# A change to a kernel

A Trainium2 kernel in raw Bass. Each change is traced through the code before it is run; then its result is given, and at the end why.

## The inputs

From the reference program:

~~~python
D_MODEL = 2048
BATCH = 1
SEQ = 256
DEPTH = 1
DEC_BATCH = 8
DEC_SEQ = 4
PAST_LEN = 2048
PAGE_SIZE = 128
N_MEM = 256
D_MIX = D_MODEL
D_A = D_MIX // 4
D_B = D_MIX // 4
D_C = D_MIX // 2
CONV_A_WIDTH = 31
S5_GROUP = 16
S5_GROUPS = D_B // S5_GROUP
S5_STATE = 64
SSD_HEAD_DIM = 64
SSD_HEADS = D_C // SSD_HEAD_DIM
SSD_GROUPS = 2
SSD_HPG = SSD_HEADS // SSD_GROUPS
SSD_STATE = 128
SSD_CONV_WIDTH = 4
SSD_CHUNK = 128
D_XBC = D_C + 2 * SSD_GROUPS * SSD_STATE
D_IN = 2 * D_A + D_B + D_C + D_XBC + SSD_HEADS
IN_SPLITS = (D_A, 2 * D_A, 2 * D_A + D_B, 2 * D_A + D_B + D_C, 2 * D_A + D_B + D_C + D_XBC)
XA_HEADS = 4
XA_HEAD_DIM = D_MODEL // XA_HEADS
D_FF = 5504
FFN_CONV_WIDTH = 3
EPS = 1e-6
kernel_name = "hymba_style_conv_s5_ssd_hybrid_step"
~~~

The reference program's inputs, by name, type and shape:

~~~text
x_prompt: float32 [1, 256, 2048]
x_sample: float32 [8, 4, 2048]
mem_prompt: float32 [1, 256, 2048]
cache_mem_k: float32 [1, 8, 256, 4, 512]
cache_mem_v: float32 [1, 8, 256, 4, 512]
state_conv_a: float32 [1, 8, 30, 512]
state_s5_re: float32 [1, 8, 32, 64]
state_s5_im: float32 [1, 8, 32, 64]
state_conv_c: float32 [1, 8, 3, 1536]
state_ssd: float32 [1, 8, 16, 64, 128]
state_ffn_conv: float32 [1, 8, 2, 5504]
norm_mix_w: float32 [1, 2048]
w_in: float32 [1, 2048, 4112]
conv_a_w: float32 [1, 31, 512]
conv_a_b: float32 [1, 512]
ln_a_w: float32 [1, 512]
ln_a_b: float32 [1, 512]
s5_lam_re: float32 [1, 32, 64]
s5_lam_im: float32 [1, 32, 64]
s5_log_dt: float32 [1, 32]
s5_b_re: float32 [1, 32, 64, 16]
s5_b_im: float32 [1, 32, 64, 16]
s5_c_re: float32 [1, 32, 16, 64]
s5_c_im: float32 [1, 32, 16, 64]
s5_d: float32 [1, 512]
s5_glu_w: float32 [1, 512, 512]
s5_glu_b: float32 [1, 512]
conv_c_w: float32 [1, 4, 1536]
conv_c_b: float32 [1, 1536]
ssd_dt_bias: float32 [1, 16]
ssd_a_log: float32 [1, 16]
ssd_d: float32 [1, 16]
ssd_norm_w: float32 [1, 1024]
w_out: float32 [1, 2048, 2048]
norm_xa_w: float32 [1, 2048]
norm_mem_w: float32 [1, 2048]
xa_wq: float32 [1, 2048, 2048]
xa_wk: float32 [1, 2048, 2048]
xa_wv: float32 [1, 2048, 2048]
xa_wo: float32 [1, 2048, 2048]
norm_ffn_w: float32 [1, 2048]
ffn_w_gate: float32 [1, 2048, 5504]
ffn_w_up: float32 [1, 2048, 5504]
ffn_conv_w: float32 [1, 3, 5504]
ffn_conv_b: float32 [1, 5504]
ffn_w_down: float32 [1, 5504, 2048]
final_norm_w: float32 [2048]
~~~

## The kernel

This version passes the check below. Parts that the changes do not touch are left out, as marked.

~~~python
import math
from contextlib import ExitStack
import concourse.bass as bass
from concourse import mybir
F32 = mybir.dt.float32
F32R = mybir.dt.float32r
ALU = mybir.AluOpType
ACT = mybir.ActivationFunctionType
AX = mybir.AxisListType
P = 128
D = 2048
KT = D // P
NP, NB, NL = 256, 8, 4
NS = NB * NL
T = NP + NS
GW = 512
GM = GW // P
SLABS = 8
D_IN = 4112
WA = 31
HA = WA - 1
UP = HA + NP
US = HA + NL
WC, HC = 4, 3
XP = HC + NP
XS = HC + NL
SG, SP_ = 32, 64
SJ = SG * SP_ // P
NH, HP, NST = 16, 64, 128
# ... lines 30 to 35 left out
EPS = 1e-6
# ... lines 37 to 42 left out
GROUP_DT = 8 * GW
SERIES = {
    "act_setup": (("s5_exp", 2), ("s5_sin", 2), ("dt_act", 5), ("s5_bus", 4), ("mem_sq", 2), ("mem_s", 1),
# ... lines 46 to 51 left out
    "dve_setup": (("s5_arg", 2), ("theta", 1), ("bc_padded", 4), ("dt_read", 1), ("dt_dve", 3),
                  ("dt_rows", 1), ("mem_v", 2), ("u_done", 8), ("conv_a", 4), ("conv_c_taps", 12)),
# ... lines 54 to 62 left out
    before = 0
# ... lines 64 to 69 left out
    def step(self, ins):
        ins.then_inc(self.sem, 1)
        self.n = self.n + 1
# ... lines 73 to 77 left out
def hymba_step(nc, I, O):
    ctx = ExitStack()
    sems = {}
    def S(name):
        name = PLACE.get(name, (name, 0))[0]
        if name not in sems:
            sems[name] = ctx.enter_context(nc.semaphore(name))
        return sems[name]
    def at(name, count):
        return S(name), count + PLACE.get(name, (name, 0))[1]
    def alloc(stack, name, shape, dt=F32):
        return stack.enter_context(nc.sbuf_tensor(name, shape, dt))
    with ctx:
# ... lines 91 to 108 left out
        msum = sb("msum", [P, 6])
# ... lines 110 to 119 left out
        mtok = alloc(lev, "mtok", [P, MT, D])
        xbr = alloc(lev, "xbr", [P, 12, XP + NB * XS])
# ... lines 122 to 126 left out
        xtok = alloc(lev, "xtok", [P, 3, D])
# ... lines 128 to 144 left out
        vtok = sb("vtok", [P, MT, D])
# ... lines 146 to 159 left out
        wdt = alloc(mixers, "wdt", [P, KT, NH])
# ... lines 161 to 168 left out
        srow = alloc(lev, "srow", [P, 2, P])
        harow = alloc(lev, "harow", [120, 2, 512])
        hcrow = alloc(lev, "hcrow", [NB * HC, 1536])
        brow = alloc(lev, "brow", [P, 2, SJ, 16])
        crow = alloc(lev, "crow", [P, 2, 4, SP_])
# ... lines 174 to 183 left out
        s0s = alloc(lev, "s0s", [P, 2, P])
        bT = alloc(lev, "bT", [P, 2, 4, P])
        cT = alloc(lev, "cT", [P, 2, 4, P])
        up = alloc(lev, "up", [P, 4, UP + NB * US])
# ... lines 188 to 190 left out
        new_c = hri[:, 1, :, :].rearrange("p a b -> p (a b)")[:, 0:12 * NB * HC]
# ... lines 192 to 214 left out
        kv = alloc(lev, "kv", [P, 2, MT, D])
# ... lines 216 to 236 left out
        spad = alloc(lev, "spad", [P, 4, NB, NL + 2])
# ... lines 238 to 245 left out
        B = [ctx.enter_context(nc.psum_tensor(f"bank{i}", [P, 512], F32)) for i in range(8)]
        def v3(ap, n):
            return ap.rearrange("p (a b) -> p a b", b=n)
        def vsplit(ap, n):
            return ap.rearrange("p (a b) -> p a b", a=n)
        def up_sample(t):
            return v3(up[:, t, UP:UP + NB * US], US)
        def xbr_sample(t):
            return v3(xbr[:, t, XP:XP + NB * XS], XS)
        NA = 8 * 8
        NKV = 8 * 8
        NS_B = NA + NKV
        G_OUT, G_Q, G_O, G_FF = 0, 4, 8, 12
        FPAIRS = FF // GW
        FTAIL = (FF - FPAIRS * GW) // P
# ... lines 261 to 267 stand in the diff
            return rows_of(w)[s][:, :, bass.ds(c0, width)] if not isinstance(c0, int) \
                else rows_of(w)[s][:, :, c0:c0 + width]
        def slab_dst(slot, width):
            return raw[:, slot, 0:2 * width].rearrange("p (k n) -> p k n", k=2)
        def wait_raw(eng, fill, slot):
            eng.wait_ge(*at(f"raw_loaded{slot}", 16 * (fill + 1)))
        def wait_used_A(eng, sl):
            if sl < 0:
                return
            if sl < NA:
                g, r = divmod(sl, 8)
                eng.wait_ge(*at("in_slab" if r < 7 else "in_acc", 7 * g + r + 1 if r < 7 else 4 * (g + 1)))
            else:
                g, r = divmod(sl - NA, 8)
# ... lines 282 to 293 left out
        def loop(eng, n, body):
            body(0)
            with eng.Fori(1, n) as i:
                body(i)
        STORES = dict(st_kv=16, st_conv_a=2, st_conv_c=6, st_conv_a_old=1, st_s5=4, st_ssd_p=1,
                      st_ssd0=4, st_ssd1=4, st_ffn=4, st_y0=6, st_y1=6)
        block = ctx.enter_context(nc.Block())
        @block.sync
        def _(sp):
# ... lines 303 to 317 stand in the diff
                          .then_inc(S("mem_loaded"), 16)
            for g in range(8):
                w = I["xa_wk"][0] if g < 4 else I["xa_wv"][0]
                for s in range(8):
                    sl = NA + 8 * g + s
                    wait_used_A(sp, sl - 4)
                    sp.dma_start(slab_dst(sl % 4, GW), slab_src(w, s, (g % 4) * GW, GW))\
                      .then_inc(S(f"raw_loaded{sl % 4}"), 16)
            def split_group(w, g, c0, width=GW):
                for s in range(8):
                    if isinstance(g, int) and g == 0 and s < 4:
                        wait_used_A(sp, NS_B + s - 4)
                    else:
                        sp.wait_ge(*at("w_lo", 8 * g + (s - 3)))
                    sp.dma_start(slab_dst(s % 4, width), slab_src(w, s, c0, width))\
                      .then_inc(S(f"raw_loaded{s % 4}"), 16)
            def four_groups(w, g0):
                loop(sp, 4, lambda i: split_group(w, g0 + i, i * GW))
            k_rows = I["cache_mem_k"][0].rearrange("b (t p) h d -> b p t (h d)", p=P)
            v_rows = I["cache_mem_v"][0].rearrange("b (t p) h d -> b p t (h d)", p=P)
            four_groups(I["w_out"][0], G_OUT)
            sp.wait_ge(*at("cat_c", 8))
            for i in range(2):
                sp.wait_ge(*at(f"st_ssd{i}", 16 * 4))
            for b in range(2):
                sp.dma_start(kv[:, b % 2, :, :], k_rows[b]).then_inc(S(f"kv_loaded{b % 2}"), 16)
            four_groups(I["xa_wq"][0], G_Q)
            for b in range(2, NB):
                sp.wait_ge(*at("kc_t", 8 * (b - 1)))
                sp.dma_start(kv[:, b % 2, :, :], k_rows[b]).then_inc(S(f"kv_loaded{b % 2}"), 16)
            for b in range(NB):
                if b < 2:
                    sp.wait_ge(*at("kc_t", 8 * (NB - 1 + b)))
                else:
                    sp.wait_ge(*at("v_lo", XH * (b - 1)))
                sp.dma_start(kv[:, b % 2, :, :], v_rows[b]).then_inc(S(f"kv_loaded{b % 2}"), 16)
            four_groups(I["xa_wo"][0], G_O)
            def gate_up(i):
                split_group(I["ffn_w_gate"][0], G_FF + 2 * i, i * GW)
                split_group(I["ffn_w_up"][0], G_FF + 1 + 2 * i, i * GW)
            loop(sp, FPAIRS, gate_up)
            split_group(I["ffn_w_gate"][0], G_FF + 2 * FPAIRS, FPAIRS * GW, FTAIL * P)
            split_group(I["ffn_w_up"][0], G_FF + 1 + 2 * FPAIRS, FPAIRS * GW, FTAIL * P)
            wd = I["ffn_w_down"][0].rearrange("(f p) n -> f p n", p=P)
            for half in range(2):
                c0 = half * DG * P
                def down(f, j):
                    sp.wait_ge(*at("w_lo", NB_DOWN + half * FT + f - 3))
                    slot = (NB_DOWN + half * FT + j) % 4
                    src = wd[f, :, c0:c0 + DG * P] if isinstance(f, int) \
                        else wd[bass.ds(f, 1), :, c0:c0 + DG * P].rearrange("a p n -> p (a n)")
                    sp.dma_start(raw[:, slot, :], src).then_inc(S(f"raw_loaded{slot}"), 16)
# ... lines 370 to 372 left out
                loop(sp, FT // 4, four)
                for j in range(FT % 4):
                    down(FT - FT % 4 + j, j)
            for name, n in STORES.items():
                sp.wait_ge(*at(name, 16 * n))
        @block.gpsimd
        def _(pool):
# ... lines 380 to 392 left out
            vneg = v3(negs[:, :], NL)
            me.step(pool.affine_select(out=vneg, in_=vneg, compare_op=ALU.is_ge, fill=-1e30,
                                       base=0, pattern=[[NL, NB], [1, NL]], channel_multiplier=-1))
# ... lines 396 to 399 left out
            me.step(pool.memset(segmask[:, NP:T:NL], 0.0))
            me.sync()
            me.step(pool.affine_select(out=vneg, in_=vneg, compare_op=ALU.is_ge, fill=-1e30,
                                       base=0, pattern=[[-NL, NB], [0, NL]], channel_multiplier=1))
# ... lines 404 to 418 left out
            for h in range(XH):
                rows_h = bmask[NS * h:NS * (h + 1), :]
                me.link(pool.affine_select(out=rows_h, in_=rows_h, compare_op=ALU.is_ge, fill=0.0,
                                           base=0, pattern=[[-NL, NB]], channel_multiplier=1))
                me.link(pool.affine_select(out=rows_h, in_=rows_h, compare_op=ALU.is_ge, fill=0.0,
                                           base=NL - 1, pattern=[[NL, NB]], channel_multiplier=-1))
# ... lines 425 to 434 left out
            for i in range(2):
                last = hsr[:, i, :, :].rearrange("p j (b l) -> p b j l", l=NL)[:, :, :, NL - 1]
                pool.tensor_copy(s0s[:, i, :].rearrange("p (b j) -> p b j", j=SJ), last).then_inc(S("s5_fin"), 1)
            me.link(pool.memset(sqt[:, :], 0.0))
            for j in range(YT):
# ... lines 440 to 449 left out
                last = eb[:, P:P + NS].rearrange("p (b l) -> p b l", l=NL)[:, :, NL - 1]
# ... lines 451 to 453 left out
            for j in range(YT):
                pool.wait_ge(*at("gated", j + 1))
                dst = ssq if j < 4 else sqt
                me.link(pool.tensor_tensor(hbuf[:, 1, :], zs[:, j, :], zs[:, j, :], ALU.mult))
                q = pool.tensor_tensor(dst[:, :], dst[:, :], hbuf[:, 1, :], ALU.add)
# ... lines 459 to 463 left out
            for n, (ready, base, summed) in enumerate((("x_out", 0, 1), ("x_o", 0, 2), ("x_down", 0, 3))):
# ... lines 465 to 486 left out
        def _(pe):
# ... lines 488 to 508 left out
            def in_group(g, hook):
                for s in range(8):
                    sl = 8 * g + s
                    wait_raw(pe, sl // 4, sl % 4)
                    w = slab_dst(sl % 4, GW)
# ... lines 514 to 552 left out
                for i in range(2):
                    q = pe.matmul(bk[r:r + 32, NP:T], lhsT=cT[:, i, jt, r:r + 32], rhs=hsr[:, i, j, :],
                                  start=i == 0, stop=i == 1, tile_position=(0, r))
                if j % 4 == 3:
                    q.then_inc(S("s5_y"), 1)
            def conf_sum(name, src, bk):
                for t in range(4):
                    pe.wait_ge(*at(name, t + 1))
                    q = mm(B[bk][:, 0:T], ones[:, :], src[:, t, :], t == 0, t == 3)
# ... lines 562 to 567 stand in the diff
                    q.then_inc(S("dt_mm"), 1)
                if x == 2:
                    pe.wait_ge(*at("hist_loaded", 16 * 9))
                    for i in range(2):
                        q = pe.transpose(B[4][:, i * P:(i + 1) * P], srow[:, i, :], ident[:, :])
                    q.then_inc(S("s0_t"), 1)
                    for c in range(2):
                        for t in range(4):
                            q = pe.transpose(B[5 + c][:, t * 120:(t + 1) * 120], harow[:, c, t * P:(t + 1) * P],
                                             ident[0:120, 0:120])
                        q.then_inc(S("s0_t"), 1)
                if x == 4:
                    pe.wait_ge(*at("s0_turned", 18))
                    for t in range(12):
# ... lines 582 to 588 stand in the diff
                    for i in range(4):
                        for t in range(4):
                            src = bpad[:, i, 4 * t:4 * t + 4, :].rearrange("p a b -> p (a b)") if i < 2 \
# ... lines 592 to 598 stand in the diff
                        for i in range(2):
                            for jt in range(4):
                                l, row = s5_lhs(i, 4 * jt + r)
                                c0 = (4 * i + jt) * NS
                                q = pe.matmul(B[4 + r][:, c0:c0 + NS], lhsT=l, rhs=uT[row:row + 32, jt, NP:T],
                                              start=True, stop=True, tile_position=(row, 0))
                        q.then_inc(S("s5_bus_mm"), 1)
                for j in range(SJ):
                    if x == S5_AT + 5 * j // 4:
                        s5_in(j)
                    if x == S5_AT + 4 + 5 * j // 4:
# ... lines 610 to 625 left out
            for t in range(4):
                pe.transpose(B[4][0:HA, t * P:(t + 1) * P], up[:, t, UP - HA:UP], ident[:, :])
# ... lines 628 to 630 left out
            for r in range(3):
                pe.wait_ge(*at("ex_read", 2 * r + 2))
                for t in range(4):
                    pe.transpose(B[4][0:HC, t * P:(t + 1) * P], xbr[:, 4 * r + t, XP - HC:XP], ident[:, :])
                for t in range(4):
                    q = pe.transpose(B[5][0:NB * HC, t * P:(t + 1) * P],
# ... lines 637 to 642 left out
            for i in range(2):
                q = pe.transpose(B[5][:, i * P:(i + 1) * P], s0s[:, i, :], ident[:, :])
# ... lines 645 to 709 left out
            def kv_group(g):
                for s in range(8):
                    sl = NA + 8 * g + s
                    wait_raw(pe, sl // 4, sl % 4)
                    w = slab_dst(sl % 4, GW)
# ... lines 715 to 765 left out
            def ssd_b(j):
# ... lines 767 to 784 left out
                for b in range(NB):
                    q = mm(B[4][:, 384 + NL * b:384 + NL * (b + 1)], s0T[:, b, :],
                           xc[:, 10 + g, NP + NL * b:NP + NL * (b + 1)])
# ... lines 788 to 975 left out
            for half in range(2):
                base = half * FT
                def down(f, j, first, last):
# ... lines 979 to 981 left out
                    for m in range(DG):
                        if first and half == 1:
# ... lines 984 to 1010 left out
        def _(sc_):
            a = sc_.activation
            me = Own(sc_, S("act_step"))
            def row_load(dst, src):
                sc_.dma_start(dst, src).then_inc(S("rows_loaded"), 16)
            def tiles(ap):
                return ap.rearrange("(k p) -> k p", p=P)
            for i, name in enumerate(("norm_mix_w", "norm_xa_w", "norm_mem_w", "norm_ffn_w")):
                row_load(rows[16 * i:16 * i + 16, 0, :], tiles(I[name][0]))
            row_load(rows[64:80, 0, :], tiles(I["final_norm_w"]))
            for i, name in enumerate(("conv_a_b", "ln_a_w", "ln_a_b", "s5_d", "s5_glu_b")):
                row_load(rows[80 + 4 * i:84 + 4 * i, 0, :], tiles(I[name][0]))
            row_load(rows[100:108, 0, :], tiles(I["ssd_norm_w"][0]))
            row_load(rows[108:120, 0, :], tiles(I["conv_c_b"][0]))
            row_load(rows[0:16, 1, :], I["s5_lam_re"][0].rearrange("(j a) p -> j (a p)", a=2))
            row_load(rows[16:32, 1, :], I["s5_lam_im"][0].rearrange("(j a) p -> j (a p)", a=2))
            row_load(pairs[32:48, :], I["s5_log_dt"][0].rearrange("(j a) -> j a", a=2))
            row_load(rows[48:96, 1, :], I["conv_c_w"][0].rearrange("w (t p) -> (w t) p", p=P))
            row_load(pairs[96:104, :], I["ssd_d"][0].rearrange("(j a) -> j a", a=2))
# ... lines 1030 to 1049 stand in the diff
                a(hT[:, :, :].rearrange("p a b -> p (a b)")[0:w, 0:D], xtok[0:w, t, :], ACT.Square,
                  accum_out=xsum[0:w, 0, t:t + 1]).then_inc(S("x_sq"), 1)
                sc_.wait_ge(*at("x_sq", t + 1))
            sc_.wait_ge(*at("norm_v", 1))
            a(xsum[:, 0, 0:2], xsum[:, 0, 0:2], ACT.Sqrt)
            a(xsum[0:NS, 0, 2:3], xsum[0:NS, 0, 2:3], ACT.Sqrt).then_inc(S("norm_s"), 1)
            sc_.wait_ge(*at("s0_turned", 17))
            a(sc[:, 0, :], prm[:, C_LDT:C_LDT + SJ], ACT.Exp).then_inc(S("s5_exp"), 1)
            sc_.wait_ge(*at("s5_arg", 1))
# ... lines 1059 to 1071 left out
            def in_evac(g):
                for m in range(GM):
                    sc_.wait_ge(*at("in_acc", 4 * g + m + 1))
                    bk = B[m]
                    bs = vsplit(bk[:, NP:T], NB)
                    if g == 0:
                        q = a(uT[:, m, :], bk[:, 0:T], ACT.Copy)
                    elif g == 1:
                        q = a(va[:, m, :], bk[:, 0:T], ACT.Copy, scale=0.5)
                    elif g == 2:
                        q = a(th[:, m, :], bk[:, 0:T], ACT.Tanh, scale=0.5)
                    elif g < 6:
                        t = 4 * (g - 3) + m
                        a(xbr[:, t, HC:XP], bk[:, 0:NP], ACT.Copy)
                        q = a(xbr_sample(t)[:, :, HC:XS], bs, ACT.Copy)
                    else:
                        q = a(zs[:, 4 * (g - 6) + m, :], bk[:, 0:T], ACT.Silu)
                    q.then_inc(S("in_read"), 1)
            in_evac(0)
            for r in range(4):
                sc_.wait_ge(*at("s5_bus_mm", r + 1))
# ... lines 1093 to 1098 stand in the diff
                  accum_out=msum[:, t:t + 1]).then_inc(S("mem_sq"), 1)
                sc_.wait_ge(*at("mem_sq", t + 1))
            sc_.wait_ge(*at("mem_v", 1))
            a(msum[:, 2:4], msum[:, 2:4], ACT.Sqrt).then_inc(S("mem_s"), 1)
# ... lines 1103 to 1110 stand in the diff
                a(dst_s, src_s, ACT.Identity, scale=w, bias=b).then_inc(S(name), 1)
            for t in range(4):
                sc_.wait_ge(*at("u_done", 2 * t + 2))
                first_tap(va[:, t, 0:NP], vsplit(va[:, t, NP:T], NB), up[:, t, 0:NP], up_sample(t)[:, :, 0:NL],
                          col(C_CAW + t), col(C_CAB + t), "tap_a")
            in_evac(4)
            in_evac(5)
            for t in range(12):
                sc_.wait_ge(*at("in_read", 12 + t + 1))
                sc_.wait_ge(*at("s0_turned", 21))
                first_tap(xc[:, t, 0:NP], vsplit(xc[:, t, NP:T], NB), xbr[:, t, 0:NP], xbr_sample(t)[:, :, 0:NL],
                          col(C_CCW + t), col(C_CCB + t), "tap_c")
            in_evac(6)
            in_evac(7)
# ... lines 1125 to 1131 left out
            sc_.dma_start(glu_w[:, :, :], I["s5_glu_w"][0].rearrange("(k p) n -> p k n", p=P))\
# ... lines 1133 to 1140 left out
            a(new_a.rearrange("p (t b l) -> p t b l", t=4, b=NB),
              up[:, :, UP:UP + NB * US].rearrange("p t (b w) -> p t b w", w=US)[:, :, :, HA:US], ACT.Copy)\
                .then_inc(S("compact"), 1)
            a(new_c.rearrange("p (t b l) -> p t b l", t=12, b=NB),
              xbr[:, :, XP:XP + NB * XS].rearrange("p t (b w) -> p t b w", w=XS)[:, :, :, XS - HC:XS], ACT.Copy)\
                .then_inc(S("compact"), 1)
            for r in range(4):
# ... lines 1148 to 1150 left out
                n_p, n_s = (HA, NS) if r == 0 else (HC, NB * HC)
# ... lines 1152 to 1154 left out
                if r == 0:
                    dst_p, dst_s, name = O["p_conv_a"][0, 0], O["s_conv_a"][0][:, HA - NL:HA, :], "st_conv_a"
                else:
                    cs = slice((r - 1) * 512, r * 512)
                    dst_p, dst_s, name = O["p_conv_c"][0, 0][:, cs], O["s_conv_c"][0][:, :, cs], "st_conv_c"
# ... lines 1160 to 1166 left out
            for i, n_ in enumerate(("re", "im")):
                sc_.dma_start(O[f"p_s5_{n_}"][0, 0].rearrange("(j a) p -> j (a p)", a=2),
                              exa[0:SJ, 0, i * P:(i + 1) * P]).then_inc(S("st_s5"), 16)
                sc_.dma_start(O[f"s_s5_{n_}"][0].rearrange("b (j a) p -> (b j) (a p)", a=2),
# ... lines 1171 to 1193 left out
            s0_src = I["state_ssd"][0].rearrange("b (j r) p n -> j (r p) b n", r=2)
            s0_dst = O["s_ssd"][0].rearrange("b (j r) p n -> j (r p) b n", r=2)
# ... lines 1196 to 1201 left out
            sc_.dma_start(O["p_ssd"][0, 0].rearrange("(j r) p n -> (r p) j n", r=2), s0T[:, :, :])\
               .then_inc(S("st_ssd_p"), 16)
            sc_.wait_ge(*at("st_ssd_p", 16))
            for j in range(8):
# ... lines 1206 to 1215 left out
                for i in range(2):
# ... lines 1217 to 1219 left out
                    a(s0T[:, 4 * i:4 * i + 4, :], v3(B[6 + i][:, :], P), ACT.Copy).then_inc(S("s0_T"), 1)
# ... lines 1221 to 1231 left out
                for t in range(MT):
                    sc_.wait_ge(*at("kv_read", 2 * g + t + 1))
                    part = vtok[:, t, (g % 4) * GW:(g % 4 + 1) * GW]
                    sc_.dma_start((O["p_mem_k"] if g < 4 else O["p_mem_v"])[0, 0][t * P:(t + 1) * P, g % 4, :], part)\
# ... lines 1236 to 1241 left out
                if g < 4:
                    for i in range(2):
                        sc_.wait_ge(*at("k_t", 2 * g + i + 1))
                        a(kT[:, 4 * g + 2 * i:4 * g + 2 * i + 2, :], v3(B[6 + i][:, :], NM), ACT.Copy)\
# ... lines 1246 to 1297 left out
            for n in range(8 + 1):
# ... lines 1299 to 1304 left out
                if n >= 1:
# ... lines 1306 to 1310 left out
                    a(pT[:, o % 2, :, :], v3(B[2 + o % 2][:, 0:NM], P), ACT.Copy).then_inc(S("pT"), 1)
                    sc_.wait_ge(*at("pv", o + 1))
                    a(hhi[:, 4 * h:4 * h + 4, l * P:(l + 1) * P], v3(B[4 + o % 2][:, :], P), ACT.Copy)\
# ... lines 1314 to 1317 left out
            for u in range(NB * XH):
                for i in range(2):
# ... lines 1320 to 1322 left out
                    a(kc_hi[:, u % 2, 2 * i:2 * i + 2, :], v3(B[4 + 2 * (u % 2) + i][:, :], NM), ACT.Copy)\
# ... lines 1324 to 1329 left out
            for h in range(XH):
                a(pTs_hi[:, :, h, h, :], v3(B[4][:, 0:NM], P)[:, :, NS * h:NS * (h + 1)], ACT.Copy)\
                    .then_inc(S("pTs_hi"), 1)
            for b in range(NB):
                sc_.wait_ge(*at(f"kv_loaded{b % 2}", 16 * ((NB + b) // 2 + 1)))
                for h in range(XH):
# ... lines 1336 to 1338 left out
                    a(v3(whi[:, n % 2, :], XD), kv[:, b % 2, :, h * XD:(h + 1) * XD], ACT.Copy)\
# ... lines 1340 to 1346 left out
            cw = I["ffn_conv_w"][0].rearrange("w (t p) -> (w t) p", p=P)
            sc_.dma_start(frow[:, 0, :], cw[0:86, :]).then_inc(S("ff_rows"), 16)
            sc_.dma_start(frow[0:3 * FT - 86, 1, :], cw[86:3 * FT, :]).then_inc(S("ff_rows"), 16)
            sc_.dma_start(frow[3 * FT - 86:86, 1, :], tiles(I["ffn_conv_b"][0])).then_inc(S("ff_rows"), 16)
            sc_.dma_start(fhrow[:, :], I["state_ffn_conv"][0].rearrange("b r c -> (b r) c"))\
# ... lines 1352 to 1359 left out
            def affine(i, m):
# ... lines 1361 to 1365 left out
                a(spad[:, m, :, 2:2 + NL], vsplit(gs[:, m, NP:T], NB), ACT.Copy).then_inc(S("aff"), 1)
# ... lines 1367 to 1396 left out
            for room, f0, nf in ((kT, 0, 4096), (vtok, 4096, FF - 4096)):
                rows_ = room[:, :, :].rearrange("p a b -> p (a b)")
                sc_.dma_start(O["p_ffn_conv"][0, 0][:, f0:f0 + nf], rows_[0:2, 0:nf]).then_inc(S("st_ffn"), 16)
                sc_.dma_start(O["s_ffn_conv"][0].rearrange("b r n -> (b r) n")[:, f0:f0 + nf],
                              rows_[2:18, 0:nf]).then_inc(S("st_ffn"), 16)
            for half in range(2):
                base = half * FT
                def down(f, j, turn):
# ... lines 1405 to 1407 left out
                    if half == 0 and isinstance(f, int) and f < 2:
# ... lines 1409 to 1421 left out
            for n in range(4):
# ... lines 1423 to 1429 left out
                for t in range(3):
# ... lines 1431 to 1433 left out
                    dst = O["y_prompt"][0, t * P:(t + 1) * P, n * 512:(n + 1) * 512] if t < 2 \
                        else O["y_sample"].rearrange("b l d -> (b l) d")[:, n * 512:(n + 1) * 512]
                    sc_.dma_start(dst, yst[0:w, slot, :]).then_inc(S(f"st_y{n % 2}"), 16)
        @block.vector
        def _(v):
            me = Own(v, S("dve_step"))
            def turned(n, *copies):
                v.wait_ge(*at("s0_t", n + 1))
                for i, (dst, src) in enumerate(copies):
                    q = v.tensor_copy(dst, src)
                q.then_inc(S("s0_turned"), 1)
            for k in range(KT):
                turned(k, (xT[:, k, :], B[4 + k % 3][:, 0:T]))
                if k == 11:
                    v.wait_ge(*at("x_sq", 3))
                    v.tensor_scalar(xsum[:, 0, 0:2], xsum[:, 0, 0:2], 1.0 / D, EPS, ALU.mult, ALU.add)
                    v.tensor_scalar(xsum[0:NS, 0, 2:3], xsum[0:NS, 0, 2:3], 1.0 / D, EPS, ALU.mult, ALU.add)\
                        .then_inc(S("norm_v"), 1)
                if k == 14:
                    v.wait_ge(*at("norm_s", 1))
                    v.reciprocal(xsum[:, 1, 0:2], xsum[:, 0, 0:2]).then_inc(S("norm_r"), 1)
                    v.reciprocal(xsum[0:NS, 1, 2:3], xsum[0:NS, 0, 2:3]).then_inc(S("norm_r"), 1)
# ... lines 1456 to 1460 left out
            turned(16, (prm[:, :], B[0][:, 0:348]))
# ... lines 1462 to 1466 left out
            def norm(n, bank, w_col, out, name, lo):
                v.wait_ge(*at("sum_mm", n + 1))
                v.tensor_scalar(rstd[:, :], B[bank][:, 0:T], 1.0 / D, EPS, ALU.mult, ALU.add)\
                    .then_inc(S("norm_v"), 1)
                v.wait_ge(*at("norm_s", n + 1))
                me.link(v.reciprocal(rstd[:, :], rstd[:, :]))
# ... lines 1473 to 1483 left out
            tt, ts, stt = v.tensor_tensor, v.tensor_scalar, v.scalar_tensor_tensor
# ... lines 1485 to 1487 left out
            me.link(ts(c(3), c(2), 1.0 / TWO_PI, MAGIC, ALU.mult, ALU.add))
            me.link(ts(c(3), c(3), MAGIC, None, ALU.subtract))
# ... lines 1490 to 1492 left out
            me.link(stt(c(5), c(4), -1.0, c(4), ALU.mult, ALU.max))
            ts(c(5), c(5), -0.5, math.pi / 2, ALU.mult, ALU.add).then_inc(S("s5_arg"), 1)
            v.wait_ge(*at("s5_sin", 2))
            me.step(tt(c(8), c(6), c(6), ALU.mult))
            me.step(stt(c(9), c(6), 2.0, c(7), ALU.mult, ALU.mult))
            me.sync()
            me.link(ts(c(8), c(8), -2.0, 1.0, ALU.mult, ALU.add))
            me.step(v.tensor_copy(c(16), c(8)))
# ... lines 1501 to 1516 stand in the diff
            me.step(tt(c(10), lr, lr, ALU.mult))
            me.step(tt(c(11), li, li, ALU.mult))
            me.sync()
            me.step(tt(c(10), c(10), c(11), ALU.add))
            me.step(ts(c(15), c(12), -1.0, None, ALU.add))
            me.sync()
            me.step(v.reciprocal(c(10), c(10)))
            me.step(tt(c(21), c(15), lr, ALU.mult))
            me.step(tt(c(22), c(13), li, ALU.mult))
            me.step(tt(c(23), c(13), lr, ALU.mult))
            me.step(tt(c(24), c(15), li, ALU.mult))
            me.sync()
            me.step(tt(c(21), c(21), c(22), ALU.add))
            me.step(tt(c(23), c(23), c(24), ALU.subtract))
            me.sync()
            me.step(tt(c(21), c(21), c(10), ALU.mult))
            me.step(tt(c(22), c(23), c(10), ALU.mult))
            me.sync()
# ... lines 1535 to 1540 stand in the diff
            me.step(tt(tmp[3], brow[:, 0, :, :], co_i, ALU.mult))
            me.sync()
            v.wait_ge(*at("consts", 1))
            for i, (x, y, op) in enumerate(((0, 1, ALU.subtract), (2, 3, ALU.add))):
                for g in range(2):
                    r = slice(64 * g, 64 * g + 64)
                    q = tt(bpad[r, i, :, 16 * g:16 * g + 16], tmp[x][r], tmp[y][r], op)
                    if g == 0:
                        me.step(q)
                q.then_inc(S("bc_padded"), 1)
            me.link(v.reduce_sum(gsel[:, 0:1], g4[:, :], axis=AX.X))
            me.link(ts(gsel[:, 1:2], gsel[:, 0:1], -1.0, 1.0, ALU.mult, ALU.add))
            me.link(ts(gneg[:, :], gsel[:, :], -1.0, None, ALU.mult))
            for i in range(2):
                m_ = gsel if i == 0 else gneg
                for g in range(2):
                    q = ts(cpad[:, i, :, g, :], crow[:, i, :, :], m_[:, g:g + 1], None, ALU.mult)
                    if g == 0:
# ... lines 1559 to 1564 stand in the diff
            v.wait_ge(*at("dt_read", 1))
            me.link(ts(R_DT, R_RAW, 0.0, None, ALU.max))
            stt(R_EXP, R_DT, -2.0, R_RAW, ALU.mult, ALU.add).then_inc(S("dt_dve"), 1)
            v.wait_ge(*at("dt_act", 2))
            ts(R_W, R_EXP, 1.0, None, ALU.add).then_inc(S("dt_dve"), 1)
            v.wait_ge(*at("dt_dve", 2))
            me.link(ts(R_T, R_W, -1.0, None, ALU.add))
            v.wait_ge(*at("dt_act", 3))
            me.link(ts(R_W, R_T, 0.0, None, ALU.is_equal))
            me.link(ts(R_T, R_T, 1e-30, None, ALU.max))
            me.link(v.reciprocal(R_T, R_T))
# ... lines 1576 to 1579 left out
            me.link(tt(R_DT, R_DT, R_T, ALU.add))
            me.link(ts(R_LN, R_DT, hcol[:, 2:3], -1.0, ALU.mult, ALU.mult))
            me.link(v.tensor_tensor_scan(R_CS, segmask[:, :], R_LN, 0.0, ALU.mult, ALU.add))
            for c0, n, w in ((0, 2, P), (NP, NB, NL)):
                seg_ = R_CS[:, c0:c0 + n * w].rearrange("p (a b) -> p a b", b=w)
                q = tt(R_END[:, c0:c0 + n * w].rearrange("p (a b) -> p a b", b=w),
                       seg_[:, :, w - 1:w].to_broadcast([NH, n, w]), seg_, ALU.subtract)
                if n == 2:
                    me.step(q)
# ... lines 1589 to 1600 stand in the diff
                    .then_inc(S("s5_yd"), 1)
            n = 1
            while n < NP:
                er, ei = sc[:, 16, :], sc[:, 17, :]
                step = min(n, 32)
                for o in range(0, n, step):
                    e_r = er.unsqueeze(2).to_broadcast([P, SJ, step])
                    e_i = ei.unsqueeze(2).to_broadcast([P, SJ, step])
# ... lines 1609 to 1635 left out
            hr = hsr[:, 0, :, :].rearrange("p j (b l) -> p j b l", l=NL)
            hi = hsr[:, 1, :, :].rearrange("p j (b l) -> p j b l", l=NL)
# ... lines 1638 to 1643 left out
            for l in range(NL):
                p_r = s0s[:, 0, :].rearrange("p (b j) -> p j b", j=SJ) if l == 0 else hr[:, :, :, l - 1]
                p_i = s0s[:, 1, :].rearrange("p (b j) -> p j b", j=SJ) if l == 0 else hi[:, :, :, l - 1]
# ... lines 1647 to 1656 left out
                if l < NL - 1:
# ... lines 1658 to 1675 left out
            for j in range(SJ):
                v.wait_ge(*at("s5_in", j + 1))
                ps = v3(B[4 + j % 2][:, :], NP)
# ... lines 1679 to 1686 left out
                me.step(tt(g_[:, 0, :], tAB[:, 0, 0, :], tAB[:, 1, 1, :], ALU.add))
                me.step(tt(g_[:, 1, :], tAB[:, 0, 1, :], tAB[:, 1, 0, :], ALU.subtract))
                me.sync()
                mag = sc[:, 14, j:j + 1].to_broadcast([P, NP])
                me.step(v.tensor_tensor_scan(g_[:, 0, :], mag, g_[:, 0, :], 0.0, ALU.mult, ALU.add))
                v.tensor_tensor_scan(g_[:, 1, :], mag, g_[:, 1, :], 0.0, ALU.mult, ALU.add)\
                    .then_inc(S("s5_scanned"), 1)
                if j >= 1:
# ... lines 1695 to 1700 stand in the diff
            last_state(SJ - 1)
            me.sync()
            for t in range(4):
                v.wait_ge(*at("in_read", 8 + t + 1))
                stt(up[:, t, HA:UP], th[:, t, 0:NP], 1.0, va[:, t, 0:NP], ALU.add, ALU.mult)\
                    .then_inc(S("u_done"), 1)
                stt(up_sample(t)[:, :, HA:US], vsplit(th[:, t, NP:T], NB), 1.0, vsplit(va[:, t, NP:T], NB),
                    ALU.add, ALU.mult).then_inc(S("u_done"), 1)
            for t in range(4):
                v.wait_ge(*at("tap_a", 2 * t + 2))
                for w in range(1, WA):
                    wc = col(C_CAW + 4 * w + t)
                    me.step(stt(va[:, t, 0:NP], up[:, t, w:w + NP], wc, va[:, t, 0:NP], ALU.mult, ALU.add))
                    vs = vsplit(va[:, t, NP:T], NB)
                    q = stt(vs, up_sample(t)[:, :, w:w + NL], wc, vs, ALU.mult, ALU.add)
# ... lines 1716 to 1722 left out
            for t in range(12):
                v.wait_ge(*at("tap_c", 2 * t + 2))
                for w in range(1, WC):
                    wc = col(C_CCW + 12 * w + t)
                    me.step(stt(xc[:, t, 0:NP], xbr[:, t, w:w + NP], wc, xc[:, t, 0:NP], ALU.mult, ALU.add))
                    vs = vsplit(xc[:, t, NP:T], NB)
                    q = stt(vs, xbr_sample(t)[:, :, w:w + NL], wc, vs, ALU.mult, ALU.add)
# ... lines 1730 to 1751 left out
            ts(rstd[:, :], B[7][:, 0:T], 1.0 / 512, EPS, ALU.mult, ALU.add).then_inc(S("conf_read"), 1)
            v.wait_ge(*at("conf_s", 1))
            me.link(v.reciprocal(rstd[:, :], rstd[:, :]))
# ... lines 1755 to 1763 left out
            src = B[4][:, 0:9 * NH].rearrange("p (q c h) -> p q c h", q=3, c=3)
            dst = tokT[:, :, :].rearrange("p (q c) h -> p q c h", q=3)
            v.tensor_copy(dst[:, :, 0:2, :], src[:, :, 0:2, :]).then_inc(S("tok_read"), 1)
            v.tensor_copy(dst[0:NS, :, 2, :], src[0:NS, :, 2, :]).then_inc(S("tok_read"), 1)
# ... lines 1768 to 1771 left out
            for c in range(3):
                w = P if c < 2 else NS
                for hf in range(2):
                    v.wait_ge(*at("x_t", 2 * c + hf + 1))
                    tt(v3(xdt[0:w, c, hf * 512:(hf + 1) * 512], HP), v3(B[2 + hf][0:w, :], HP),
                       per_head(0, c, w, 8 * hf, 8), ALU.mult).then_inc(S("xdt"), 1)
                v.wait_ge(*at("b_t", c + 1))
                v.tensor_copy(btok[0:w, c, :, :], v3(B[5][0:w, 0:2 * P], P)).then_inc(S("btok"), 1)
# ... lines 1780 to 1782 left out
            v.tensor_copy(cbs[:, :, :], v3(B[7][0:NS, 0:2 * NS], NS)).then_inc(S("cb_read"), 1)
            v.wait_ge(*at("xdt", 6))
            tt(v3(xds[:, :], HP), v3(xdt[:, 0, :], HP), per_head(2, 0, P), ALU.mult).then_inc(S("xds"), 1)
# ... lines 1786 to 1788 left out
            tt(v3(xds[:, :], HP), v3(xdt[:, 1, :], HP), per_head(2, 1, P), ALU.mult).then_inc(S("xds"), 1)
            v.wait_ge(*at("st_mm", 2))
            v.wait_ge(*at("st_read", 2))
            me.link(tt(v3(xds[:, :], HP), v3(pvT[:, :], HP), ecl[:, :].unsqueeze(2).to_broadcast([P, NH, HP]),
# ... lines 1793 to 1797 left out
            me.step(v.tensor_copy(s0T[:, 0:4, :], v3(B[2][:, :], P)))
            v.tensor_copy(s0T[:, 4:8, :], v3(B[3][:, :], P)).then_inc(S("st_out"), 1)
# ... lines 1800 to 1804 left out
            tt(v3(xds[0:NS, :], HP), v3(xdt[0:NS, 2, :], HP), per_head(2, 2, NS), ALU.mult).then_inc(S("xds"), 1)
            for j in range(YT):
# ... lines 1807 to 1824 left out
                for i in range(2):
                    part = s0[:, j % 2, 4 * i:4 * i + 4, :]
                    tt(part, v3(B[6 + i][:, :], NST), part, ALU.add).then_inc(S("upd_read"), 1)
# ... lines 1828 to 1868 left out
            def first_group_after_norm(n, g, w_col, name, evac, meanwhile=None):
# ... lines 1870 to 1877 left out
                v.tensor_scalar(rstd[:, :], B[4][:, 0:T], 1.0 / D, EPS, ALU.mult, ALU.add)\
# ... lines 1879 to 1881 left out
                me.link(v.reciprocal(rstd[:, :], rstd[:, :]))
            split(G_OUT, 0)
            split(G_OUT, 1)
            for g in range(2):
# ... lines 1886 to 1888 left out
                ts(rstd[:, :] if g == 0 else hbuf[:, 0, :], B[2 + g][:, 0:T], 1.0 / 512, EPS, ALU.mult, ALU.add)\
                    .then_inc(S("gate_read"), 1)
            for g in range(2):
                v.wait_ge(*at("gate_s", g + 1))
                buf = rstd[:, :] if g == 0 else hbuf[:, 0, :]
                me.link(v.reciprocal(buf, buf))
# ... lines 1895 to 1913 left out
            def row_max(src, n, name):
                me.link(v.reduce_max(sm[:, n, 0:1], src, axis=AX.X))
                ts(sm[:, n, 1:2], sm[:, n, 0:1], -SCALE, None, ALU.mult).then_inc(S(name), 1)
            def normalise(buf, n, name):
                me.link(v.reciprocal(sm[:, n, 3:4], sm[:, n, 2:3]))
                ts(buf, buf, sm[:, n, 3:4], None, ALU.mult).then_inc(S(name), 1)
            for n in range(8 + 1):
# ... lines 1921 to 1925 left out
                if n >= 1:
# ... lines 1927 to 1929 left out
                    tt(hlo[:, 4 * h:4 * h + 4, l * P:(l + 1) * P], v3(B[4 + o % 2][:, :], P),
# ... lines 1931 to 1935 left out
            def keep(b, name, acc, bank, n):
                if b == 0:
                    q = ts(acc, bank[:, 0:n], bmask[:, 0:1], None, ALU.mult)
# ... lines 1939 to 1948 left out
            for u in range(NB * XH):
                for i in range(2):
                    v.wait_ge(*at("kc_hi", 2 * u + i + 1))
                    half = slice(2 * i, 2 * i + 2)
                    tt(kc_lo[:, u % 2, half, :], v3(B[4 + 2 * (u % 2) + i][:, :], NM),
                       kc_hi[:, u % 2, half, :].bitcast(F32), ALU.subtract).then_inc(S("kc_lo"), 1)
# ... lines 1955 to 1961 left out
            for h in range(XH):
                v.wait_ge(*at("pTs_hi", 4))
                tt(pTs_lo[:, :, h, h, :], v3(B[4][:, 0:NM], P)[:, :, NS * h:NS * (h + 1)],
                   pTs_hi[:, :, h, h, :].bitcast(F32), ALU.subtract).then_inc(S("pTs_lo"), 1)
            for n in range(NB * XH):
                b, h = divmod(n, XH)
                v.wait_ge(*at("v_hi", n + 1))
                tt(v3(wlo[:, n % 2, :], XD), kv[:, b % 2, :, h * XD:(h + 1) * XD],
                   v3(whi[:, n % 2, :], XD).bitcast(F32), ALU.subtract).then_inc(S("v_lo"), 1)
# ... lines 1971 to 1981 left out
            def ffn_columns():
                v.wait_ge(*at("ff_t", 1))
                v.tensor_copy(fprm[:, :, :], v3(B[5][:, 0:4 * FT], FT)).then_inc(S("ff_cols"), 1)
# ... lines 1985 to 1999 left out
            def taps(i, m):
# ... lines 2001 to 2010 left out
                stt(cs, spad[:, m, :, 1:1 + NL], w1, cs, ALU.mult, ALU.add).then_inc(S("tap_step"), 1)
# ... lines 2012 to 2015 left out
                stt(cs, spad[:, m, :, 0:NL], w0, cs, ALU.mult, ALU.add)
                gc = one(gcol, f)
                v.tensor_copy(gc[:, 0:2], gs[:, m, NP - 2:NP])
                v.tensor_copy(v3(gc[:, 2:18], 2), spad[:, m, :, NL:NL + 2]).then_inc(S("taps"), 1)
# ... lines 2020 to 2056 left out
            for half in range(2):
                base = half * FT
# ... lines 2059 to 2067 left out
                if half == 1:
# ... lines 2069 to 2078 left out
OUTPUTS = [
    ("y_prompt", (1, NP, D)), ("y_sample", (NB, NL, D)),
    ("p_conv_a", (1, 1, HA, 512)), ("p_s5_re", (1, 1, SG, SP_)), ("p_s5_im", (1, 1, SG, SP_)),
    ("p_conv_c", (1, 1, HC, 1536)), ("p_ssd", (1, 1, NH, HP, NST)), ("p_ffn_conv", (1, 1, 2, FF)),
    ("p_mem_k", (1, 1, NM, XH, XD)), ("p_mem_v", (1, 1, NM, XH, XD)),
    ("s_conv_a", (1, NB, HA, 512)), ("s_s5_re", (1, NB, SG, SP_)), ("s_s5_im", (1, NB, SG, SP_)),
    ("s_conv_c", (1, NB, HC, 1536)), ("s_ssd", (1, NB, NH, HP, NST)), ("s_ffn_conv", (1, NB, 2, FF)),
# ... lines 2086 to 2102 left out
~~~

## The check

Each version is built for the chip and then run in the instruction-level simulator with its race detector on. The run must end, and the outputs must be finite and agree with the reference within bounds. A version can fail by a data race, a semaphore race, a deadlock, NaN or inf, wrong values, a read of memory that it has not written, or a refusal by the build. The simulator fills memory that was never written with NaN and refuses most reads of bytes that still belong to an earlier tile.

## Change 1, to the kernel above

~~~diff
--- before.py
+++ after.py
@@ -261,7 +261,7 @@
         NG_B = G_FF + 2 * FPAIRS + 2
         NB_DOWN = NG_B * 8
         DG = 8
-        S5_AT = 14
+        S5_AT = 13
         w_in = I["w_in"][0]
         rows_of = lambda w: w.rearrange("(s k p) n -> s p k n", k=2, p=P)
         def slab_src(w, s, c0, width):
@@ -303,15 +303,32 @@
             for t in range(2):
                 sp.dma_start(xtok[:, t, :], I["x_prompt"][0, t * P:(t + 1) * P, :]).then_inc(S("x_loaded"), 16)
             sp.dma_start(xtok[0:NS, 2, :], I["x_sample"].rearrange("b l d -> (b l) d")).then_inc(S("x_loaded"), 16)
-            with nc.allow_non_contiguous_dma(reason="16 columns of w_in"):
-                sp.dma_start(wdt[:, :, :], w_in.rearrange("(k p) n -> p k n", p=P)[:, :, GROUP_DT:D_IN])\
-                  .then_inc(S("wdt_loaded"), 16)
+            def first_states():
+                with nc.allow_non_contiguous_dma(reason="16 columns of w_in"):
+                    sp.dma_start(wdt[:, :, :], w_in.rearrange("(k p) n -> p k n", p=P)[:, :, GROUP_DT:D_IN])\
+                      .then_inc(S("wdt_loaded"), 16)
+                def hist_load(dst, src):
+                    sp.dma_start(dst, src).then_inc(S("hist_loaded"), 16)
+                for i, name in enumerate(("state_s5_re", "state_s5_im")):
+                    hist_load(srow[:, i, :], I[name][0].rearrange("b (j a) p -> (b j) (a p)", a=2))
+                conv_a_rows = I["state_conv_a"][0].rearrange("b r c -> (b r) c")
+                for c in range(2):
+                    hist_load(harow[:, c, :], conv_a_rows[c * 120:(c + 1) * 120, :])
+                hist_load(hcrow[:, :], I["state_conv_c"][0].rearrange("b r c -> (b r) c"))
+                for i, name in enumerate(("s5_b_re", "s5_b_im")):
+                    hist_load(brow[:, i, :, :], I[name][0].rearrange("(j a) p h -> (a p) j h", a=2))
+                for i, name in enumerate(("s5_c_re", "s5_c_im")):
+                    hist_load(crow[:, i, :, :], I[name][0].rearrange("g h p -> (g h) p").rearrange("(t q) p -> q t p", q=P))
+                sp.dma_start(O["s_conv_a"][0][:, 0:HA - NL, :], I["state_conv_a"][0][:, NL:HA, :])\
+                   .then_inc(S("st_conv_a_old"), 16)
             for g, cg_ in enumerate(GORDER):
                 for s in range(8):
                     sl = 8 * g + s
                     wait_used_A(sp, sl - 4)
                     sp.dma_start(slab_dst(sl % 4, GW), slab_src(w_in, s, cg_ * GW, GW))\
                       .then_inc(S(f"raw_loaded{sl % 4}"), 16)
+                    if sl == 3:
+                        first_states()
                 if g == 1:
                     for t in range(MT):
                         sp.dma_start(mtok[:, t, :], I["mem_prompt"][0, t * P:(t + 1) * P, :])\
@@ -562,6 +579,7 @@
                 q.then_inc(S("conf_mm"), 1)
             def hook_in(x):
                 if x == 1:
+                    pe.wait_ge(*at("wdt_loaded", 16))
                     for k in range(KT):
                         pe.wait_ge(*at("hmix", k + 1))
                         q = mm(B[7][0:NH, 0:T], wdt[:, k, :], hT[:, k, :], k == 0, k == KT - 1)
@@ -582,7 +600,7 @@
                         q = pe.transpose(B[4][:, t * 24:(t + 1) * 24], hcrow[:, t * P:(t + 1) * P],
                                          ident[0:24, 0:24])
                     q.then_inc(S("s0_t"), 1)
-                if x == 5:
+                if x == 7:
                     pe.wait_ge(*at("bc_padded", 4))
                     pe.wait_ge(*at("dt_read", 1))
                     pe.wait_ge(*at("s0_turned", 21))
@@ -592,7 +610,7 @@
                                 else cpad[:, i - 2, t, :, :].rearrange("p a b -> p (a b)")
                             q = pe.transpose(B[4 + i][:, t * P:(t + 1) * P], src, ident[:, :])
                         q.then_inc(S("s0_t"), 1)
-                if x == 9:
+                if x == 10:
                     pe.wait_ge(*at("s0_turned", 25))
                     pe.wait_ge(*at("in_read", 4))
                     for r in range(4):
@@ -1030,20 +1048,6 @@
             row_load(rows[0:124, 2, :], I["conv_a_w"][0].rearrange("w (t p) -> (w t) p", p=P))
             sc_.dma_start(hcol[:, 0:1], I["ssd_a_log"][0].unsqueeze(1)).then_inc(S("hcol_loaded"), 16)
             sc_.dma_start(hcol[:, 1:2], I["ssd_dt_bias"][0].unsqueeze(1)).then_inc(S("hcol_loaded"), 16)
-            def hist_load(dst, src):
-                sc_.dma_start(dst, src).then_inc(S("hist_loaded"), 16)
-            for i, name in enumerate(("state_s5_re", "state_s5_im")):
-                hist_load(srow[:, i, :], I[name][0].rearrange("b (j a) p -> (b j) (a p)", a=2))
-            conv_a_rows = I["state_conv_a"][0].rearrange("b r c -> (b r) c")
-            for c in range(2):
-                hist_load(harow[:, c, :], conv_a_rows[c * 120:(c + 1) * 120, :])
-            hist_load(hcrow[:, :], I["state_conv_c"][0].rearrange("b r c -> (b r) c"))
-            for i, name in enumerate(("s5_b_re", "s5_b_im")):
-                hist_load(brow[:, i, :, :], I[name][0].rearrange("(j a) p h -> (a p) j h", a=2))
-            for i, name in enumerate(("s5_c_re", "s5_c_im")):
-                hist_load(crow[:, i, :, :], I[name][0].rearrange("g h p -> (g h) p").rearrange("(t q) p -> q t p", q=P))
-            sc_.dma_start(O["s_conv_a"][0][:, 0:HA - NL, :], I["state_conv_a"][0][:, NL:HA, :])\
-               .then_inc(S("st_conv_a_old"), 16)
             sc_.wait_ge(*at("x_loaded", 48))
             for t in range(3):
                 w = P if t < 2 else NS
@@ -1093,6 +1097,8 @@
                 a(hsr[:, :, :, :].rearrange("p i (a r) n -> p i a r n", r=4)[:, :, :, r, :],
                   B[4 + r][:, 0:8 * NS].rearrange("p (i a n) -> p i a n", i=2, a=4), ACT.Copy)\
                     .then_inc(S("s5_bus"), 1)
+            in_evac(1)
+            in_evac(2)
             sc_.wait_ge(*at("mem_loaded", 32))
             for t in range(MT):
                 a(zs[:, :, :].rearrange("p a b -> p (a b)")[:, 0:D], mtok[:, t, :], ACT.Square,
@@ -1103,8 +1109,6 @@
             sc_.wait_ge(*at("mem_v", 2))
             for t in range(MT):
                 a(mtok[:, t, :], mtok[:, t, :], ACT.Copy, scale=msum[:, 4 + t:5 + t]).then_inc(S("memn"), 1)
-            in_evac(1)
-            in_evac(2)
             in_evac(3)
             def first_tap(dst, dst_s, src, src_s, w, b, name):
                 a(dst, src, ACT.Identity, scale=w, bias=b).then_inc(S(name), 1)
@@ -1501,16 +1505,6 @@
             me.step(v.tensor_copy(c(17), c(9)))
             me.step(v.memset(tabC[:, :, 0:1], 1.0))
             v.memset(tabS[:, :, 0:1], 0.0).then_inc(S("theta"), 1)
-            turned(17, (s0s[:, :, :], v3(B[4][:, 0:256], P)))
-            me.step(v.memset(up[:, :, 0:HA], 0.0))
-            me.step(v.memset(xbr[:, :, 0:HC], 0.0))
-            for half in range(2):
-                dsts = []
-                for t in range(4):
-                    dsts.append((up_sample(t)[:, 4 * half:4 * half + 4, 0:HA],
-                                 v3(B[5 + half][:, t * 120:(t + 1) * 120], HA)))
-                turned(18 + half, *dsts)
-            turned(20, *[(xbr_sample(t)[:, :, 0:HC], v3(B[4][:, t * 24:(t + 1) * 24], HC)) for t in range(12)])
             v.wait_ge(*at("s5_exp", 2))
             me.step(tt(c(12), c(14), c(8), ALU.mult))
             me.step(tt(c(13), c(14), c(9), ALU.mult))
@@ -1535,6 +1529,7 @@
             co_r = c(21).unsqueeze(2).to_broadcast([P, SJ, 16])
             co_i = c(22).unsqueeze(2).to_broadcast([P, SJ, 16])
             tmp = [v3(zs[:, i, 0:SJ * 16], 16) for i in range(4)]
+            v.wait_ge(*at("hist_loaded", 16 * 9))
             me.step(tt(tmp[0], brow[:, 0, :, :], co_r, ALU.mult))
             me.step(tt(tmp[1], brow[:, 1, :, :], co_i, ALU.mult))
             me.step(tt(tmp[2], brow[:, 1, :, :], co_r, ALU.mult))
@@ -1559,6 +1554,15 @@
                         me.step(q)
                 q.then_inc(S("bc_padded"), 1)
             me.step(ts(gcol_b[:, :], prm[:, C_GLB:C_GLB + 4], 0.5, None, ALU.mult))
+            turned(17, (s0s[:, :, :], v3(B[4][:, 0:256], P)))
+            me.step(v.memset(up[:, :, 0:HA], 0.0))
+            me.step(v.memset(xbr[:, :, 0:HC], 0.0))
+            for half in range(2):
+                dsts = []
+                for t in range(4):
+                    dsts.append((up_sample(t)[:, 4 * half:4 * half + 4, 0:HA],
+                                 v3(B[5 + half][:, t * 120:(t + 1) * 120], HA)))
+                turned(18 + half, *dsts)
             v.wait_ge(*at("dt_mm", 1))
             v.wait_ge(*at("dt_act", 1))
             ts(R_RAW, B[7][0:NH, 0:T], hcol[:, 1:2], None, ALU.add).then_inc(S("dt_read"), 1)
@@ -1589,12 +1593,9 @@
             q.then_inc(S("dt_dve"), 1)
             v.wait_ge(*at("dt_act", 5))
             v.tensor_scalar(diag[:, :], ident[0:NH, 0:NH], hcol[:, 3:4], None, ALU.mult).then_inc(S("dt_rows"), 1)
+            turned(20, *[(xbr_sample(t)[:, :, 0:HC], v3(B[4][:, t * 24:(t + 1) * 24], HC)) for t in range(12)])
             for i in range(4):
                 turned(21 + i, ((bT if i < 2 else cT)[:, i % 2, :, :], v3(B[4 + i][:, :], P)))
-            v.wait_ge(*at("mem_sq", 2))
-            ts(msum[:, 2:4], msum[:, 0:2], 1.0 / D, EPS, ALU.mult, ALU.add).then_inc(S("mem_v"), 1)
-            v.wait_ge(*at("mem_s", 1))
-            v.reciprocal(msum[:, 4:6], msum[:, 2:4]).then_inc(S("mem_v"), 1)
             def s5_y(jt):
                 v.wait_ge(*at("s5_y", jt + 1))
                 stt(uT[:, jt, :], uT[:, jt, :], col(C_S5D + jt), B[6 + jt % 2][:, 0:T], ALU.mult, ALU.add)\
@@ -1695,6 +1696,10 @@
                     s5_turn_back(j - 1)
                 if j == 8:
                     s5_y(0)
+                    v.wait_ge(*at("mem_sq", 2))
+                    ts(msum[:, 2:4], msum[:, 0:2], 1.0 / D, EPS, ALU.mult, ALU.add).then_inc(S("mem_v"), 1)
+                    v.wait_ge(*at("mem_s", 1))
+                    v.reciprocal(msum[:, 4:6], msum[:, 2:4]).then_inc(S("mem_v"), 1)
                 if j == 12:
                     s5_y(1)
             s5_turn_back(SJ - 1)
~~~

### Trace

1. Hunks in order.
- `S5_AT` goes 14 to 13. It shifts every `s5_in(j)` and the slot four steps later.
- SP: `first_states()` is called at `sl == 3`. It issues `wdt`, nine `hist_loaded` loads and the `st_conv_a_old` store.
- PE: `wdt_loaded` wait at `x == 1`. The `bpad`/`cpad` transposes (B4-B7) move from x 5 to 7, the bus matmuls (B4-B7) from 9 to 10.
- ACT: the history loads are gone. `in_evac(1)` and `in_evac(2)` come before the memory squares.
- DVE: turned 17-19 move after `gcol_b`, turned(20) after `dt_rows`. A `hist_loaded` wait stands before the `brow` products. Both `mem_v` steps move into `j == 8`.

2. SP loads. Slabs 0-3 pass `wait_used_A(sp, sl - 4)` with negative values and return, so `first_states` is issued unconditionally. The loads number 2 `srow` + 2 `harow` + 1 `hcrow` + 2 `brow` + 2 `crow` = 9, and every waiter asks `16 * 9` = 144, the full total. Partial completions of mixed DMAs cannot satisfy it. That matters because the Trainium skill's DMA page says completion is not FIFO per issuing engine.

3. Can the first reader of each loaded buffer run early? `wdt`: PE now waits `wdt_loaded` 16 before `mm(B[7]...)`. `srow` and `harow`: PE waits 144 at `x == 2`. `hcrow` at `x == 4` is later on PE. `brow`: turned(17) used to give DVE that order through PE. It has moved below, but `v.wait_ge(*at("hist_loaded", 16 * 9))` stands before the first `tt(tmp[0], brow...)`. `crow` in the `cpad` products comes later on DVE. All are closed. `st_conv_a_old` is DRAM to DRAM, and `STORES` still waits for its one completion.

4. What unit is x? In the old code group 2 needed group 1's evacuation, which on ACT stood behind `s5_bus_mm`, issued at `x == 9`. With four hooks per group, 9 would lie in group 2 and the passing version would hang. So x counts slabs: group g holds x = 8g to 8g+7.

5. DVE/PE handshake on `s0_t`/`s0_turned`. DVE reaches turned(17) after `bc_padded`, whose inputs are `brow`, `crow`, the factors `co_r` and `co_i`, and constants, none from a later PE step. It waits `s0_t` 18, from x 2. Turned 18 and 19 wait 19 and 20, also x 2. PE at x 4 waits `s0_turned` 18, which turned(17) gives, then writes B4 and makes `s0_t` 21. DVE does `dt_read` meanwhile; `dt_mm` came at x 1. The dt chain waits `dt_act` 1 to 5. The ACT lines that make these are left out, but the series list puts `dt_act` before `s5_bus`. DVE then does turned(20), giving 21. PE at x 7 waits `bc_padded` 4, `dt_read` 1 and `s0_turned` 21, all available. `s0_t` 22-25 answer turned 21-24.

6. Banks at x 7: B4 held `hcrow`, read by turned(20). B5 and B6 held `harow`, read by turned 18 and 19. B7 held dt, read at `dt_read`. All are ordered by the waits. At x 10, `s0_turned` 25 frees B4-B7, and `in_read` 4 gives `uT`. Group 0's `in_acc` comes by slab 7, so ACT can supply it.

7. The merged semaphores: does an order in `SERIES` break? `dve_setup` lists s5_arg, theta, bc_padded, dt_read, dt_dve, dt_rows, mem_v, u_done, conv_a, conv_c_taps. DVE still produces `mem_v` after `dt_rows` and before `u_done`, which follows the whole j loop. `act_setup` has s5_bus, then mem_sq, mem_s. Moving `in_evac` between them adds only `in_read`, which was already interleaved through `in_evac(0)`. Offsets remain valid. The remaining series are left out.

8. Cycle around `mem_v`. ACT now does `in_evac(2)`, which needs `in_acc` 12 at slab 23, before `mem_sq`. DVE waits `mem_sq` 2 in iteration 8. It first needs `s5_in` 9, at x = 13 + 10 = 23, and `s5_y` 1, from j = 3 at x = 17 + 3 = 20. What does PE need of DVE up to slab 23? The output of j = 5 falls at 17 + 6 = 23, and its turn-back is done in DVE iteration 6. `s5_in(8)` needs the bank of j = 6. Neither needs iteration 8's tail. Output j = 7, at x 25, needs `s5_turn_back(7)`, which stands before the mem wait in iteration 8. No cycle appears.

9. ACT then waits `mem_v` before `in_evac(3)`. Group 3's own matmuls (slabs 24-31) need of ACT only `in_read` 12, already given. Group 4 at slab 32 needs `in_evac(3)`, by which time DVE has passed j = 8. The last trip, `s5_in(15)`, is at 13 + 18 = 31, and its output at 35 in group 4. ACT `first_tap` waits `u_done`, which needs the end of the j loop and the last turn-back, hence PE up to the output of j = 13 at x 33 in group 4, whose `in_evac(3)` ACT has already done. `in_evac(4)` follows before slab 40. `mem_loaded` is issued after slab 15's load, so it cannot be withheld.

10. `zs`: the memory Square overwrites its first 2048 elements. The DVE `tmp` readers precede `bc_padded`, thence x 7, `s0_turned` 25, `s5_bus_mm` and ACT. Table building precedes DVE iteration 5, which slab 23's matmuls need through the hook at x 22. Yet the Square may now overlap iterations 6 to 8, where formerly DVE waited `mem_sq` before the loop. Whether `tAB` or `g_` shares bytes with `zs` is in left-out lines; nothing printed says so.

11. `va` and `th`: their writes formerly overlapped table building too, so the window grows only toward the bus step. Before it DVE has printed work on `bT`/`cT` only. `msum`: ts after `mem_sq` 2, Sqrt after `mem_v` 1, reciprocal after `mem_s`, scale after `mem_v` 2. Complete.

12. Moved memsets of `up` and `xbr` write 0:HA and 0:HC, disjoint from the sample columns and from ACT's `HC:XP`. Later `me.link` calls in the dt chain wait for those steps. Reader `tap_a` follows `u_done`; `tap_c` waits `s0_turned` 21. `c(12)` reads `c(8)` and `c(13)` reads `c(9)`, whose link and sync stand above the removed block, so no wait needed for these two reads left with it.

13. `S5_AT` 13 against bus at 10: `s5_in(0)` rewrites B4, which ACT reads for `s5_bus`. The body of `s5_in` is left out; slab distance never ordered this pair, and the order on PE is unchanged.

14. Weighing: every printed handshake closes and no cycle appears. The riskiest new access is DVE's read of `brow`, closed by the added `hist_loaded` wait. What remains open is unseen scratch aliasing with `zs`. The forecast is a pass.

Verdict before the run: it passes the check (chance of passing: 80 in 100).

### Result

The version passed the check.

## Why change 1 passed

A near version failed with a data race:

~~~text
RaceCondition: Single-core race (core 0)
READ(wdt) without proper synchronization with prior op WRITE(wdt) that updates wdt_loaded to 16, but this READ only waited on wdt_loaded >= 0. The prior op is SDMA packets on HWDGE queue of SP (qSPDynamicHW) engines 0,1,2,3,4,5,6,7,8,9,10,11,12,13,14,15 (#7 on engine 0).
Prior Instruction I-59 :  SP DMACopy out=[dt.float32@wdt_set:[[256, 128], [16, 16], [1, 16]]] in=[dt.float32@in_w_in_set+4096:[[4112, 128], [526336, 16], [1, 16]]] queue=qSPDynamicHW mode=Copy oob_is_err=True cce_op=AluOpType.bypass single_packet=False ant_dge_precooked=True  update:S[wdt_loaded]+=16
[cut]
~~~

From that version to this one:

~~~diff
--- before.py
+++ after.py
@@ -580,4 +580,5 @@
             def hook_in(x):
                 if x == 1:
+                    pe.wait_ge(*at("wdt_loaded", 16))
                     for k in range(KT):
                         pe.wait_ge(*at("hmix", k + 1))
@@ -1529,4 +1530,5 @@
             co_i = c(22).unsqueeze(2).to_broadcast([P, SJ, 16])
             tmp = [v3(zs[:, i, 0:SJ * 16], 16) for i in range(4)]
+            v.wait_ge(*at("hist_loaded", 16 * 9))
             me.step(tt(tmp[0], brow[:, 0, :, :], co_r, ALU.mult))
             me.step(tt(tmp[1], brow[:, 1, :, :], co_i, ALU.mult))
~~~

The easiest place to break was the read of `wdt` at `x == 1`. This version keeps it right with `pe.wait_ge(*at("wdt_loaded", 16))` before the `mm(B[7][0:NH, 0:T], wdt[:, k, :], ...)` loop. The near version lacks that line, and its message names exactly this pair: the `wdt` write I-59 on the SP queue, and a read that "only waited on wdt_loaded >= 0".

In the earlier kernel SP issued `wdt` before slab 0. PE's `wait_raw` on a slab then likely covered it. The DMA skill page says a semaphore increment lands only after every earlier write from that SDMA engine, and the message puts `wdt` on engines 0 to 15. That printed kernel shows no direct wait at the hook. Now `first_states()` runs at `sl == 3`, behind slabs 0 to 3, so the waits for slabs 0 and 1 say nothing about `wdt`.

The second added line does the same for `brow`. Formerly `turned(17, ...)` stood above the products. It waited for `s0_t` 18, which PE gave only after `hist_loaded` 144. With that block moved below, `v.wait_ge(*at("hist_loaded", 16 * 9))` must stand first. Its absence would likely be a second race. The message does not show it, and that single omission was not run.

The deciding rule, that a reader must have a wait that covers the DMA's full count, directly or through another wait, comes from the skill page and the message.

On a chip. No chip run of this version is shown, and a pass in the simulator leaves that open.

The trace in hindsight. The forecast was right. Step 3 decided it: it gave `wdt` its wait at `x == 1` and tied the `brow` wait to the moved `turned(17)`. It did not say why `wdt` had needed no such wait before.



Recounted: 9 loads make 144; `s5_in(8)` falls at 23, `s5_in(15)` at 31 and its output at 35; `in_acc` 12 ends slab 23.

Steps 5, 8, 10 and 13 leaned on left-out lines: the `dt_act` producers, the body of `s5_in`, and the room of `tAB` and `g_`. Step 4 inferred the unit of x. The pass settles, for the simulator, the doubts about a cycle at `mem_v` and about sharing with `zs`.

To carry over. When a DMA load is moved behind other transfers on its queue, or a block holding a cross-engine wait is moved below a read, check that each first reader still has a wait covering that load's full count.
